# A change to a kernel

A Trainium2 kernel in raw Bass. Each change is traced through the code before it is run; then its result is given, and at the end why.

## The inputs

From the reference program:

~~~python
D_MODEL = 1024
BATCH = 1
SEQ = 256
DEPTH = 2
DEC_BATCH = 8
DEC_SEQ = 1
PAST_LEN = 2048
PAGE_SIZE = 128
N_EVEN = (DEPTH + 1) // 2
N_ODD = DEPTH // 2
SSD_HEAD_DIM = 64
SSD_HEADS = 16
D_SSD = SSD_HEADS * SSD_HEAD_DIM
SSD_GROUPS = 4
SSD_HEADS_PER_GROUP = SSD_HEADS // SSD_GROUPS
SSD_STATE = 128
SSD_CONV = 4
SSD_CHUNK = 128
SSD_CONV_DIM = D_SSD + 2 * SSD_GROUPS * SSD_STATE
DT_MIN = 0.001
DT_MAX = 0.1
GMLP_CHUNK = 128
GMLP_GROUPS = 8
D_GMLP = D_MODEL
GMLP_GROUP_DIM = D_GMLP // GMLP_GROUPS
IN_DIM = D_SSD + SSD_CONV_DIM + SSD_HEADS + 2 * D_GMLP
MIX_DIM = D_SSD + D_GMLP
D_CONF = D_MODEL
CONF_KERNEL = 31
D_FF = 2816
N_EXPERTS = 8
TOP_K = 2
RMS_EPS = 1e-6
LN_EPS = 1e-5
kernel_name = "hybrid_ssd_gmlp_conformer_moe_step"
~~~

The reference program's inputs, by name, type and shape:

~~~text
x_prompt: float32 [1, 256, 1024]
x_sample: float32 [8, 1, 1024]
state_ssm: float32 [1, 8, 16, 64, 128]
state_ssd_conv: float32 [1, 8, 3, 2048]
state_conf_conv: float32 [1, 8, 30, 1024]
norm_mix_even: float32 [1, 1024]
w_in_even: float32 [1, 1024, 5136]
ssd_conv_w: float32 [1, 4, 2048]
ssd_conv_b: float32 [1, 2048]
ssd_dt_bias: float32 [1, 16]
ssd_a_log: float32 [1, 16]
ssd_d: float32 [1, 16]
ssd_norm: float32 [1, 1024]
gmlp_ln_g: float32 [1, 1024]
gmlp_ln_b: float32 [1, 1024]
gmlp_w_s: float32 [1, 8, 128, 128]
gmlp_b_s: float32 [1, 8, 128]
w_out_even: float32 [1, 2048, 1024]
norm_ffn_even: float32 [1, 1024]
ffn_w_gate: float32 [1, 1024, 2816]
ffn_w_up: float32 [1, 1024, 2816]
ffn_w_down: float32 [1, 2816, 1024]
norm_mix_odd: float32 [1, 1024]
conf_w1: float32 [1, 1024, 2048]
conf_b1: float32 [1, 2048]
conf_dw_w: float32 [1, 31, 1024]
conf_dw_b: float32 [1, 1024]
conf_ln_g: float32 [1, 1024]
conf_ln_b: float32 [1, 1024]
conf_w2: float32 [1, 1024, 1024]
conf_b2: float32 [1, 1024]
norm_ffn_odd: float32 [1, 1024]
moe_router: float32 [1, 1024, 8]
moe_w_gate: float32 [1, 8, 1024, 2816]
moe_w_up: float32 [1, 8, 1024, 2816]
moe_w_down: float32 [1, 8, 2816, 1024]
final_norm: float32 [1024]
~~~

## The kernel

This version passes the check below. Parts that the changes do not touch are left out, as marked.

~~~python
from contextlib import ExitStack
import concourse.bass as bass
from concourse import mybir
F32 = mybir.dt.float32
I32 = mybir.dt.int32
ALU = mybir.AluOpType
ACT = mybir.ActivationFunctionType
AX = mybir.AxisListType
P = 128
D = 1024
DC = D // P
TP = 256
TS = 8
T = TP + TS
BLK = 3
ROWS = (P, P, TS)
XBC = 16
HEADS = 16
HD = 64
GR = 4
NST = 128
# ... lines 22 to 35 stand in the diff
NEG_BIG = -1e30
PARAMS = (("norm_mix_even", 8), ("ssd_conv_b", 16), ("ssd_norm", 8), ("gmlp_ln_g", 8), ("gmlp_ln_b", 8),
# ... lines 38 to 45 left out
def psum_tiles():
    out = []
    def add(name, *drained):
        out.append((name, drained))
# ... lines 50 to 120 left out
    add("lg", ("lg_ready", 2))
    for i in range(6):
# ... lines 123 to 128 stand in the diff
    RING = 7
    ctx = ExitStack()
    with ctx:
        def sb(name, cols, dt=F32, parts=P):
            return ctx.enter_context(nc.sbuf_tensor(name, [parts, cols], dt))
        sems = {}
        def sem(name):
            if name not in sems:
                sems[name] = ctx.enter_context(nc.semaphore(name))
            return sems[name]
# ... lines 139 to 141 left out
        ring = sb("ring", 4 * 6144)
# ... lines 143 to 146 left out
        ident = sb("ident", P)
        ones = sb("ones", P)
        upper = sb("upper", P)
        supper = sb("supper", P)
        negm = sb("negm", P)
# ... lines 152 to 158 stand in the diff
        bsrow = sb("bsrow", DC * P, parts=1)
        row16 = sb("row16", 16, parts=1)
        region = sb("region", 20800)
        def reg(at, n):
            return region[:, at:at + n]
# ... lines 164 to 216 left out
        CA0 = 7920
# ... lines 218 to 222 left out
        CC = reg(CA0 + 8240, DC * T).rearrange("p (c t) -> p c t", c=DC)
        crw = reg(CA0 + 10352, 1024)
        sgb = reg(CA0 + 11376, 2 * T).rearrange("p (s t) -> p s t", s=2)
        siluG = reg(CA0 + 11904, 2 * T).rearrange("p (s t) -> p s t", s=2)
# ... lines 227 to 241 stand in the diff
        m2 = rt[:, 72:96]
        mask = rt[:, 96:120]
        tmp24 = rt[:, 120:144]
        v12 = rt[:, 144:150]
# ... lines 246 to 264 stand in the diff
            return psum[NUM[name] % RING]
        def filled(eng, name):
            eng.wait_ge(sem("psum_full"), NUM[name] + 1)
# ... lines 268 to 272 left out
        NSM = len(small_steps)
        NBIG = len(big_steps)
        LAST_TILE = [("xbc", 4 * k + 3) for k in range(4)] + [(x, 4 * k + 3) for x in "vuz" for k in range(2)]
# ... lines 276 to 280 left out
        STEP = {}
# ... lines 282 to 287 left out
        SLOT_BASE = [arrived[f"w_slot{s}"] for s in range(4)]
        SLOT_USES = [len(range(s, LOADS, 4)) for s in range(4)]
        for s in range(4):
            sem(f"w_slot{s}")
# ... lines 292 to 298 left out
        bc = lambda ap, axis, shape: ap.unsqueeze(axis).broadcast_to(shape)
        block = ctx.enter_context(nc.Block())
        @block.sync
        def _(sp):
# ... lines 303 to 328 left out
            for s in small_steps + big_steps:
                n, slot, name, _ = STEP[s]
                dst = wview(s)
                if n == 0:
                    sp.wait_ge(sem("x_loaded"), 48)
# ... lines 334 to 336 left out
                elif n < NSM + 2:
                    sp.wait_ge(sem("fst_stored"), 16)
                    sp.wait_ge(sem("vrow_stored"), 16)
                    sp.wait_ge(sem("crow_stored"), 32)
# ... lines 341 to 361 left out
                for to, of in pieces:
                    sp.dma_start(to, of).then_inc(sem(name), 16)
# ... lines 364 to 366 left out
                if n == 2:
                    sp.dma_start(wrt[:, :].rearrange("p (c e) -> p c e", c=DC),
                                  i["moe_router"][0].rearrange("(c p) e -> p c e", p=P)).then_inc(sem("router_loaded"), 16)
                    sp.dma_start(bsrow[0:1, :], i["gmlp_b_s"].rearrange("a g t -> a (g t)")).then_inc(sem("bs_loaded"), 16)
                    sp.dma_start(o["ssd_conv_sample"][0, :, 0:2, :], i["state_ssd_conv"][0, :, 1:3, :]).then_inc(
# ... lines 372 to 403 stand in the diff
            order = [0]
            def then(ins):
                order[0] += 1
                ins.then_inc(sem("pool_step"), 1)
                pool.wait_ge(sem("pool_step"), order[0])
            then(g.memset(ident[:, :], 0.0))
            g.affine_select(out=ident[:, :], in_=ident[:, :], compare_op=ALU.not_equal, fill=1.0, base=0,
                            pattern=[[-1, P]], channel_multiplier=1).then_inc(sem("ident_ready"), 1)
            g.memset(ones[:, :], 1.0).then_inc(sem("ones_ready"), 1)
            then(g.memset(esel, 0.0))
            g.affine_select(out=esel.rearrange("h c (s m) -> h c s m", s=2),
                            in_=esel.rearrange("h c (s m) -> h c s m", s=2), compare_op=ALU.not_equal, fill=1.0,
                            base=0, pattern=[[-2, DC], [-1, 2], [0, HD]],
                            channel_multiplier=1).then_inc(sem("esel_ready"), 1)
            then(g.memset(bsel, 0.0))
            g.affine_select(out=bsel, in_=bsel, compare_op=ALU.not_equal, fill=1.0, base=0,
                            pattern=[[-1, TS], [0, P]], channel_multiplier=1).then_inc(sem("const_ready"), 1)
            then(g.memset(upper[:, :], 1.0))
            g.affine_select(out=upper[:, :], in_=upper[:, :], compare_op=ALU.is_ge, fill=0.0, base=0,
                            pattern=[[1, P]], channel_multiplier=-1).then_inc(sem("const_ready"), 1)
            then(g.memset(supper[:, :], 1.0))
            g.affine_select(out=supper[:, :], in_=supper[:, :], compare_op=ALU.is_gt, fill=0.0, base=0,
                            pattern=[[1, P]], channel_multiplier=-1).then_inc(sem("const_ready"), 1)
# ... lines 427 to 433 stand in the diff
                            pattern=[[0, DC], [-1, P]], channel_multiplier=1).then_inc(sem("wsn_ready"), 1)
# ... lines 435 to 443 left out
            def decay(b):
                pool.wait_ge(sem(f"st_loaded{b % 4}"), 16 * (b // 4 + 1))
                s = st[:, b % 4]
                g.tensor_tensor(s, s, bc(drv[:, :, 8 + b], 2, [P, DC, NST]), ALU.mult).then_inc(sem("st_decayed"), 1)
# ... lines 448 to 464 left out
            last.then_inc(sem("ctmp_ready"), 1)
            for n, c in enumerate(POOL_CHUNKS):
                pool.wait_ge(sem("ca_ready"), c + 1)
                dst = CC[:, c, 0:TP]
# ... lines 469 to 479 left out
            g.affine_select(out=ltm.rearrange("p (e j) -> p e j", e=EXP), in_=ltm.rearrange("p (e j) -> p e j", e=EXP),
                            compare_op=ALU.is_gt, fill=0.0, base=0, pattern=[[1, EXP], [-1, EXP]],
                            channel_multiplier=0).then_inc(sem("route_const"), 1)
# ... lines 483 to 488 stand in the diff
                pool.wait_ge(sem(f"st_stored{b}"), 32)
# ... lines 490 to 496 left out
        def _(act):
# ... lines 498 to 517 left out
            for k in range(2):
                filled(act, ("wsT", k))
                a.activation(wsT[:, 512 * k:512 * (k + 1)], tile(("wsT", k))[:, :], ACT.Copy).then_inc(
                    sem("wsT_ready"), 1)
            filled(act, "cbufT")
            a.activation(cbuf, tile("cbufT")[:, 0:384].rearrange("p (c k) -> p c k", c=XBC), ACT.Copy).then_inc(
                sem("cbuf_ready"), 1)
            for c in range(XBC + 2):
                if c < XBC:
                    filled(act, ("xbc", c))
                    a.activation(raw[:, c, 3:3 + T], tile(("xbc", c))[:, 0:T], ACT.Copy).then_inc(sem("raw_ready"), 1)
# ... lines 529 to 662 left out
            for k in range(2):
                filled(act, ("crw", k))
                a.activation(crw[0:38, 512 * k:512 * (k + 1)], tile(("crw", k))[0:38, :], ACT.Copy).then_inc(
# ... lines 666 to 688 left out
            for k in range(6):
                filled(act, ("xt2", k))
                n = ROWS[k // 2]
                a.activation(acc[0:n, k // 2, 512 * (k % 2):512 * (k % 2) + 512], tile(("xt2", k))[0:n, :],
                             ACT.Copy).then_inc(sem("acc_ready"), 1)
            for k in range(6):
# ... lines 695 to 697 left out
                n = ROWS[k // 2]
                a.activation(htok[0:n, k // 2, 512 * (k % 2):512 * (k % 2) + 512], tile(("ht", k))[0:n, :],
# ... lines 700 to 728 stand in the diff
                a.activation(ssum[0:n, k:k + 1], ssum[0:n, k:k + 1], ACT.Sqrt, scale=1.0 / D,
                             bias=eps[0:n, 0:1]).then_inc(sem("fin_root"), 1)
            yp = o["y_prompt"][0].rearrange("(k p) d -> p k d", p=P)
            for k in range(BLK):
                act.wait_ge(sem("out_ready"), k + 1)
                dst = yp[:, k] if k < 2 else o["y_sample"].rearrange("b s d -> (b s) d")
                act.dma_start(dst, acc[0:ROWS[k], k, :]).then_inc(sem("y_stored"), 16)
        @block.vector
        def _(dve):
            v = nc.vector
            order = [0]
            def then(ins):
                order[0] += 1
                ins.then_inc(sem("dve_step"), 1)
                dve.wait_ge(sem("dve_step"), order[0])
            def after(ins):
                order[0] += 1
                ins.then_inc(sem("dve_step"), 1)
            def reach():
                dve.wait_ge(sem("dve_step"), order[0])
# ... lines 749 to 761 left out
            for k in range(6):
# ... lines 763 to 765 left out
                v.tensor_copy(XT[:, 4 * (k % 2):4 * (k % 2) + 4, P * (k // 2):P * (k // 2) + n], src).then_inc(
# ... lines 767 to 1000 left out
                v.tensor_tensor(CC[:, c, :], CC[:, c, :], rstd[:, :], ALU.mult).then_inc(sem("cc_norm"), 1)
# ... lines 1002 to 1012 stand in the diff
            filled(dve, "lg")
# ... lines 1014 to 1016 left out
            dve.wait_ge(sem("route_const"), 2)
# ... lines 1018 to 1039 left out
            v.tensor_tensor(v12[:, 0:3], v12[:, 0:3], v12[:, 3:6], ALU.subtract).then_inc(sem("gate_diff"), 1)
# ... lines 1041 to 1049 left out
            after(v.tensor_copy(cnt, tile("pos")[:, 24:32]))
            v.tensor_scalar(posm, tile("pos")[:, 0:24], 1000.0, None, ALU.add).then_inc(sem("pos_ready"), 1)
# ... lines 1052 to 1119 stand in the diff
                dve.wait_ge(sem("fin_root"), k + 1)
                r = ssum[0:n, k:k + 1]
# ... lines 1122 to 1125 left out
        def _(pe):
            mm, tr = nc.tensor.matmul, nc.tensor.transpose
            turn = [0]
            def claim(name):
# ... lines 1130 to 1132 left out
                if n >= RING:
                    for s, value in TILES[n - RING][1]:
                        pe.wait_ge(sem(s), value)
# ... lines 1136 to 1138 left out
            def weights(step):
                _, _, name, value = STEP[step]
                pe.wait_ge(sem(name), value)
# ... lines 1142 to 1149 left out
            def stat(name, ready, first, SQ, c, n=DC):
# ... lines 1151 to 1153 left out
                pe.wait_ge(sem(ready), first + c + 1)
# ... lines 1155 to 1205 left out
            for k in range(4):
                ps = claim(("crow", k))
                for j in range(4):
                    ins = tr(ps[0:11, P * j:P * (j + 1)], raw[:, 4 * k + j, T - 8:T + 3], ident[:, :])
                done(ins)
            def sample_bc(k):
# ... lines 1212 to 1218 stand in the diff
                w = weights(("in", 4112 + 512 * s)).rearrange("p (c n) -> p c n", c=DC)
                for j in range(4):
# ... lines 1221 to 1457 left out
            for k in range(BLK):
                mm(ps[:, 8 * k:8 * k + 8], supper[:, :], mask[:, 8 * k:8 * k + 8], start=True, stop=k == 0)
                for b in range(k):
                    mm(ps[:, 8 * k:8 * k + 8], ones[:, :], mask[:, 8 * b:8 * b + 8], start=False, stop=b == k - 1)
            for b in range(BLK):
# ... lines 1463 to 1538 stand in the diff
        'gmlp_w_s', 'gmlp_b_s', 'w_out_even', 'norm_ffn_even', 'ffn_w_gate', 'ffn_w_up', 'ffn_w_down',
# ... lines 1540 to 1551 left out
    arrays, ins, outs = {}, {}, {}
# ... lines 1553 to 1555 left out
        ins[name] = nc.dram_tensor(f"in_{name}_dram", a.shape, _mybir.dt.from_np(a.dtype), kind="ExternalInput").ap()
# ... lines 1557 to 1561 left out
~~~

## The check

Each version is built for the chip and then run in the instruction-level simulator with its race detector on. The run must end, and the outputs must be finite and agree with the reference within bounds. A version can fail by a data race, a semaphore race, a deadlock, NaN or inf, wrong values, a read of memory that it has not written, or a refusal by the build. The simulator fills memory that was never written with NaN and refuses most reads of bytes that still belong to an earlier tile.

## Change 1, to the kernel above

~~~diff
--- before.py
+++ after.py
@@ -22,14 +22,23 @@
 FF = 2816
 FC = FF // P
 EXP = 8
-CAP = 112
-ROUNDS = 3
+SEQ_RANK = (0, 4, 1, 5, 2, 3, 6, 7)
+SEQ_CAP = (128, 64, 128, 64, 128, 128, 64, 64)
+STATIC = 7
+XROUNDS = 4
+PIECES = 24
+MSLOT = 3072
+QCH = 352
+QALL = 4 * QCH
+DBLK = ((0, 2), (2, 5), (5, 8), (8, 11))
+GATE_DONE = (2, 6, 12, 16)
+UP_DONE = (4, 8, 14, 18)
 KC = 31
 POOL_CHUNKS = (0,)
 PE_CHUNKS = (3, 6)
 DVE_CHUNKS = (1, 2, 4, 5, 7)
 DIAGS = 40
-ITEMS = EXP * ROUNDS
+ITEMS = 1 + EXP * XROUNDS
 LOADS = FF // 256
 RMS_EPS = 1e-6
 LN_EPS = 1e-5
@@ -123,6 +132,34 @@
         add(("ht", i), ("htok_ready", i + 1))
     add("pos", ("pos_ready", 1))
     return out
+def bank_uses():
+    at = [1, 1]
+    out = []
+    for s in range(EXP + 1):
+        cap = SEQ_CAP[min(s, EXP - 1)]
+        def use(*banks):
+            got = tuple(at[b - 4] if b in banks else None for b in (4, 5))
+            for b in banks:
+                at[b - 4] += 1
+            return got
+        item = {"start": tuple(at)}
+        if s:
+            item["selT"] = use(4)
+        item["T0"] = use(4) if cap == 64 else use(4, 5)
+        if s:
+            item["scat"] = use(4, 5)
+            use(4, 5)
+            use(4, 5)
+        item["T1"] = use(5) if cap == 64 else use(4, 5)
+        item["T2"] = use(4) if cap == 64 else use(4, 5)
+        item["gather"] = use(4, 5)
+        item["T3"] = use(5) if cap == 64 else use(4, 5)
+        out.append(item)
+    return out
+USES = bank_uses()
+STEP4 = USES[EXP]["start"][0] - USES[EXP - 1]["start"][0]
+STEP5 = USES[EXP]["start"][1] - USES[EXP - 1]["start"][1]
+MULS = [sum(4 * SEQ_CAP[k] // 64 for k in range(s)) for s in range(EXP + 1)]
 def build(nc, i, o):
     TILES = psum_tiles()
     NUM = {name: n for n, (name, _) in enumerate(TILES)}
@@ -152,7 +189,8 @@
         bselt = sb("bselt", TS * P, parts=TS)
         bsel = bselt[0:TS, :].rearrange("k (b m) -> k b m", b=TS)
         par = sb("par", 512)
-        iota = sb("iota", CAP)
+        iota = sb("iota", P)
+        iota64 = sb("iota64", P)
         rstd = sb("rstd", T)
         muS = sb("muS", T)
         eps = sb("eps", 2)
@@ -227,15 +265,19 @@
         ctail = reg(CA0 + 12432, 64)
         ptmp = siluG.rearrange("p s t -> p (s t)")[:, 0:2 * TP].rearrange("p (s t) -> p s t", s=2)
         htok = reg(0, 3072).rearrange("p (k d) -> p k d", k=BLK)
-        acc = reg(CA0, 3072).rearrange("p (k d) -> p k d", k=BLK)
-        ysb = reg(CA0 + 3072, 1024)
-        xg = reg(CA0 + 4096, DC * CAP).rearrange("p (c j) -> p c j", c=DC)
-        Sel = reg(CA0 + 4992, BLK * CAP).rearrange("p (k j) -> p k j", k=BLK)
-        SelG = reg(CA0 + 5328, BLK * CAP).rearrange("p (k j) -> p k j", k=BLK)
-        SelGT = reg(CA0 + 5664, BLK * P)
-        hact = reg(CA0 + 6048, 4 * CAP).rearrange("p (s f j) -> p s f j", s=2, f=2)
-        sgm = reg(CA0 + 6496, 4 * CAP).rearrange("p (s f j) -> p s f j", s=2, f=2)
-        rt = reg(CA0 + 6944, 1152)
+        act_sb = reg(3072, 2 * QALL).rearrange("p (r q) -> p r q", r=2)
+        fsq = reg(3072, 1024)
+        hTt = reg(5888, 2816)
+        hT128 = hTt.rearrange("p (b r j) -> p b r j", r=2, j=P)
+        hT64 = hTt[:, 0:1408].rearrange("p (b r j) -> p b r j", r=2, j=64)
+        acc = reg(8704, 3072).rearrange("p (k d) -> p k d", k=BLK)
+        ysb = reg(11776, 1024)
+        xg = reg(12800, 1024).rearrange("p (c j) -> p c j", c=DC)
+        Sel = reg(13824, BLK * P).rearrange("p (k j) -> p k j", k=BLK)
+        SelG = reg(14208, BLK * P).rearrange("p (k j) -> p k j", k=BLK)
+        SelGT = reg(14592, BLK * P)
+        sgm = reg(14976, 2 * QCH).rearrange("p (s j) -> p s j", s=2)
+        rt = reg(15680, 1408)
         L = rt[:, 0:24]
         rank = rt[:, 24:48]
         m1 = rt[:, 48:72]
@@ -246,19 +288,29 @@
         gt12 = rt[:, 150:162]
         valid = rt[:, 162:165]
         cnt = rt[:, 165:173]
-        nrf = rt[:, 173:176]
+        nrf = rt[:, 173:179]
         cmp1 = rt[:, 192:384]
         cmp2 = rt[:, 384:576]
         ltm = rt[:, 576:640]
         posm = rt[:, 640:664]
         gate = rt[:, 664:688]
-        NT = ITEMS + 2
+        NT = EXP + EXP * XROUNDS + 1
         ptab = rt[:, 700:700 + 3 * NT].rearrange("p (k n) -> p k n", k=BLK)
-        gtab = rt[:, 800:800 + 3 * NT].rearrange("p (k n) -> p k n", k=BLK)
-        ssum = rt[:, 900:903]
-        fgain = reg(CA0 + 8096, 1024)
-        fsq = reg(3072, 1024)
-        tint = sb("tint", 2, I32, parts=1)
+        gtab = rt[:, 830:830 + 3 * NT].rearrange("p (k n) -> p k n", k=BLK)
+        ssum = rt[:, 960:963]
+        eidx = rt[:, 964:972]
+        seqr = rt[:, 972:980]
+        capv = rt[:, 980:988]
+        key = rt[:, 988:996]
+        rank8 = rt[:, 996:1004]
+        ordf = rt[:, 1004:1012]
+        over = rt[:, 1012:1020]
+        pm = rt[:, 1020:1044]
+        gm = rt[:, 1044:1068]
+        perm = rt[:, 1072:1136]
+        pt1 = rt[:, 1136:1328]
+        fgain = reg(17088, 1024)
+        tint = sb("tint", 10, I32, parts=1)
         psum = [ctx.enter_context(nc.psum_tensor(f"ps{b}", [P, 512], F32)) for b in range(8)]
         STAT = psum[7]
         def tile(name):
@@ -372,32 +424,49 @@
                         sem("moved"), 16)
                     sp.dma_start(o["conf_conv_sample"][0, :, 0:29, :], i["state_conf_conv"][0, :, 1:30, :]).then_inc(
                         sem("moved"), 16)
-            def expert(e, t, first=False):
-                g = i["moe_w_gate"][0, bass.ds(e, 1)].rearrange("a (c p) n -> p (a c) n", p=P)
-                u = i["moe_w_up"][0, bass.ds(e, 1)].rearrange("a (c p) n -> p (a c) n", p=P)
-                d = i["moe_w_down"][0, bass.ds(e, 1)].rearrange("a (f p) n -> p (a f) n", p=P)
-                for k in range(LOADS):
-                    slot = k % 4
-                    last = k - 4 if k >= 4 else ((LOADS - 1 - k) // 4 * 4 + k) - LOADS
-                    if first and last < 0:
-                        filled(sp, LAST_TILE[last])
-                    else:
-                        sp.wait_ge(sem("w_used"), t * LOADS + (last + 1))
-                    dst = ring[:, 6144 * slot:6144 * (slot + 1)]
-                    for j, (to, of) in enumerate((
-                            (dst[:, 0:2048].rearrange("p (c n) -> p c n", c=DC), g[:, :, 256 * k:256 * (k + 1)]),
-                            (dst[:, 2048:4096].rearrange("p (c n) -> p c n", c=DC), u[:, :, 256 * k:256 * (k + 1)]),
-                            (dst[:, 4096:6144].rearrange("p (f n) -> p f n", f=2), d[:, 2 * k:2 * k + 2, :]))):
-                        sp.dma_start(to, of).then_inc(sem(f"w_slot{slot}"), 16)
-            expert(0, 0, first=True)
-            with sp.Fori(1, EXP) as e:
-                expert(e, e)
+            def expert(e, seq, begun=True):
+                g = i["moe_w_gate"][0, bass.ds(e, 1)].rearrange("a (c p) (r q) -> p (a c) r q", p=P, r=2)
+                u = i["moe_w_up"][0, bass.ds(e, 1)].rearrange("a (c p) (r q) -> p (a c) r q", p=P, r=2)
+                d = i["moe_w_down"][0, bass.ds(e, 1)].rearrange("a (b p) n -> p (a b) n", p=P)
+                def load_up(n, k):
+                    for m, w in ((0, g), (1, u)):
+                        for j in range(2):
+                            at = n + 2 * m + j
+                            slot = at % 8
+                            if begun or at >= 8:
+                                sp.wait_ge(sem("w_used"), seq * PIECES + (at - 7))
+                            dst = ring[:, MSLOT * slot:MSLOT * slot + 2816].rearrange("p (c r q) -> p c r q", c=4, r=2)
+                            for r in range(2):
+                                sp.dma_start(dst[:, :, r, :], w[:, 4 * j:4 * j + 4, r, QCH * k:QCH * (k + 1)]).then_inc(
+                                    sem(f"mw{slot}"), 16)
+                def load_down(n, k):
+                    b0, b1 = DBLK[k]
+                    for r in range(2):
+                        slot = (n + r) % 8
+                        if begun or n + r >= 8:
+                            sp.wait_ge(sem("w_used"), seq * PIECES + (n + r - 7))
+                        dst = ring[:, MSLOT * slot:MSLOT * slot + 1024 * (b1 - b0)].rearrange("p (b n) -> p b n", b=b1 - b0)
+                        sp.dma_start(dst, d[:, 11 * r + b0:11 * r + b1, :]).then_inc(sem(f"mw{slot}"), 32)
+                load_up(0, 0)
+                load_up(4, 1)
+                load_down(8, 0)
+                load_up(10, 2)
+                load_up(14, 3)
+                load_down(18, 1)
+                load_down(20, 2)
+                load_down(22, 3)
+            sp.wait_ge(sem("ord_ready"), 1)
+            def chosen(s):
+                return sp.value_load(tint[0:1, s], min_val=0, max_val=EXP - 1)
+            expert(chosen(slice(2, 3)), 0, False)
+            with sp.Fori(1, EXP) as s:
+                expert(chosen(bass.ds(s + 2, 1)), s)
             sp.wait_ge(sem("rounds_ready"), 1)
-            rounds = sp.value_load(tint[0:1, 1:2], min_val=1, max_val=ROUNDS)
+            rounds = sp.value_load(tint[0:1, 1:2], min_val=1, max_val=XROUNDS + 1)
             with sp.If(rounds > 1):
                 with sp.Fori(1, rounds) as r:
-                    with sp.Fori(0, EXP) as e:
-                        expert(e, r * EXP + e)
+                    with sp.Fori(0, EXP) as s:
+                        expert(chosen(bass.ds(s + 2, 1)), r * EXP + s)
         @block.gpsimd
         def _(pool):
             g = nc.gpsimd
@@ -427,7 +496,9 @@
             then(g.memset(negm[:, :], 0.0))
             g.affine_select(out=negm[:, :], in_=negm[:, :], compare_op=ALU.is_ge, fill=NEG_BIG, base=0,
                             pattern=[[1, P]], channel_multiplier=-1).then_inc(sem("const_ready"), 1)
-            g.iota(iota[:, :], pattern=[[1, CAP]], base=0, channel_multiplier=0,
+            g.iota(iota[:, :], pattern=[[1, P]], base=0, channel_multiplier=0,
+                   allow_small_or_imprecise_dtypes=True).then_inc(sem("const_ready"), 1)
+            g.iota(iota64[:, :], pattern=[[0, 2], [1, P // 2]], base=0, channel_multiplier=0,
                    allow_small_or_imprecise_dtypes=True).then_inc(sem("const_ready"), 1)
             pool.wait_ge(sem("ws_loaded"), 16)
             g.affine_select(out=wsn, in_=wsn, compare_op=ALU.is_ge, fill=0.0, base=0,
@@ -483,6 +554,11 @@
             then(g.memset(valid, 1.0))
             g.affine_select(out=valid[:, 2:3], in_=valid[:, 2:3], compare_op=ALU.is_gt, fill=0.0, base=TS,
                             pattern=[[0, 1]], channel_multiplier=-1).then_inc(sem("route_const"), 1)
+            g.iota(eidx, pattern=[[1, EXP]], base=0, channel_multiplier=0,
+                   allow_small_or_imprecise_dtypes=True).then_inc(sem("route_const"), 1)
+            for s in range(EXP):
+                g.memset(seqr[:, s:s + 1], float(SEQ_RANK[s])).then_inc(sem("route_const"), 1)
+                g.memset(capv[:, s:s + 1], float(SEQ_CAP[s])).then_inc(sem("route_const"), 1)
             pool.dma_start(fgain[:, :], i["final_norm"].rearrange("(a n) -> a n", a=1).broadcast_to([P, D])).then_inc(
                 sem("fgain_loaded"), 16)
             for b in range(4):
@@ -700,29 +776,65 @@
                              ACT.Copy).then_inc(sem("htok_ready"), 1)
             act.wait_ge(sem("gate_diff"), 1)
             a.activation(gt12[:, 0:3], v12[:, 0:3], ACT.Exp).then_inc(sem("gate_exp"), 1)
+            def moe_xg(cap, n4):
+                act.wait_ge(sem("t_full4"), n4 + 1)
+                a.activation(xg[:, 0:4, 0:cap], psum[4][:, 0:4 * cap].rearrange("p (c j) -> p c j", c=4),
+                             ACT.Copy).then_inc(sem("t_free4"), 1)
+            def moe_item(s, t):
+                cap = SEQ_CAP[s]
+                reps = cap // 64
+                used = PIECES * s + t * PIECES
+                def silu(k):
+                    act.wait_ge(sem("w_used"), used + GATE_DONE[k])
+                    for r in range(reps):
+                        n = MULS[s] + reps * k + r
+                        if n >= 2:
+                            act.wait_ge(sem("moe_mul"), t * 4 + (n - 1))
+                        a.activation(sgm[:, n % 2], psum[r if reps == 2 else k % 2][:, 0:QCH], ACT.Silu).then_inc(
+                            sem("moe_silu"), 1)
+                def columns(k):
+                    b0, b1 = DBLK[k]
+                    n4, n5 = USES[s][f"T{k}"]
+                    nb = b1 - b0
+                    if n4 is not None:
+                        act.wait_ge(sem("t_full4"), t * STEP4 + (n4 + 1))
+                        src = psum[4][:, 0:P * nb]
+                        if cap == P:
+                            a.activation(hT128[:, b0:b1, 0, :], src.rearrange("p (b j) -> p b j", b=nb), ACT.Copy).then_inc(
+                                sem("t_free4"), 1)
+                        else:
+                            a.activation(hTt[:, P * b0:P * b1], src, ACT.Copy).then_inc(sem("t_free4"), 1)
+                    if n5 is not None:
+                        act.wait_ge(sem("t_full5"), t * STEP5 + (n5 + 1))
+                        src = psum[5][:, 0:P * nb]
+                        if cap == P:
+                            a.activation(hT128[:, b0:b1, 1, :], src.rearrange("p (b j) -> p b j", b=nb), ACT.Copy).then_inc(
+                                sem("t_free5"), 1)
+                        else:
+                            a.activation(hTt[:, P * b0:P * b1], src, ACT.Copy).then_inc(sem("t_free5"), 1)
+                silu(0)
+                silu(1)
+                columns(0)
+                silu(2)
+                columns(1)
+                silu(3)
+                columns(2)
+                moe_xg(SEQ_CAP[min(s + 1, EXP - 1)], t * STEP4 + USES[s]["gather"][0])
+                columns(3)
+                act.wait_ge(sem("w_used"), used + PIECES)
+                width = 512 if cap == P else 256
+                a.activation(ysb[:, 0:width], psum[6][:, 0:width], ACT.Copy).then_inc(sem("ysb_lo"), 1)
+            moe_xg(SEQ_CAP[0], 0)
+            for s in range(STATIC):
+                moe_item(s, 0)
             act.wait_ge(sem("rounds_ready"), 1)
-            items = act.value_load(tint[0:1, 0:1], min_val=EXP, max_val=ITEMS)
-            act.wait_ge(sem("gathered"), 1)
-            a.activation(xg[:, 0:4], psum[4][:, 0:4 * CAP].rearrange("p (c j) -> p c j", c=4),
-                         ACT.Copy).then_inc(sem("xg_lo"), 1)
+            items = act.value_load(tint[0:1, 0:1], min_val=1, max_val=ITEMS)
             with act.Fori(0, items) as t:
-                for k in range(LOADS):
-                    act.wait_ge(sem("gu_full"), t * LOADS + (k + 1))
-                    act.wait_ge(sem("moe_act"), t * LOADS + max(k, 1))
-                    a.activation(sgm[:, k % 2], psum[k % 2][:, 0:2 * CAP].rearrange("p (f j) -> p f j", f=2),
-                                 ACT.Silu).then_inc(sem("moe_silu"), 1)
-                act.wait_ge(sem("gathered"), t + 2)
-                a.activation(xg[:, 0:4], psum[4][:, 0:4 * CAP].rearrange("p (c j) -> p c j", c=4),
-                             ACT.Copy).then_inc(sem("xg_lo"), 1)
-                act.wait_ge(sem("w_used"), t * LOADS + LOADS)
-                act.wait_ge(sem("scatter_full"), (t + 1) * 6)
-                a.activation(ysb[0:CAP, 0:512], psum[2][0:CAP, :], ACT.Copy).then_inc(sem("ysb_lo"), 1)
+                moe_item(STATIC, t)
             for k in range(BLK):
                 n = ROWS[k]
-                if k == 0:
-                    act.wait_ge(sem("moe_scatter"), items * 6 + 7)
-                else:
-                    act.wait_ge(sem("fin_sq"), k)
+                act.wait_ge(sem("t_free4"), items * STEP4 + (USES[EXP]["scat"][0] - STEP4 + k + 1))
+                act.wait_ge(sem("t_free5"), items * STEP5 + (USES[EXP]["scat"][1] - STEP5 + k + 1))
                 a.activation(fsq[0:n, :], acc[0:n, k, :], ACT.Square, accum_out=ssum[0:n, k:k + 1]).then_inc(
                     sem("fin_sq"), 1)
                 act.wait_ge(sem("fin_sq"), k + 1)
@@ -1002,11 +1114,7 @@
             residual(2, "w2", "conf_b2")
             norm(3, "norm_ffn_odd")
             after(v.memset(htok[:, 2, :], 0.0))
-            v.memset(SelGT[:, :], 0.0).then_inc(sem("moe_scatter"), 1)
-            v.memset(hact[:, :, :, :].rearrange("p s f j -> p (s f j)"), 0.0).then_inc(sem("moe_act"), 1)
-            v.memset(ysb[:, 0:512], 0.0).then_inc(sem("ysb_lo"), 1)
-            v.memset(ysb[:, 512:1024], 0.0).then_inc(sem("ysb_hi"), 1)
-            after(v.memset(rt[:, 700:900], -1000.0))
+            after(v.memset(rt[:, 700:953], -1000.0))
             then(v.memset(L, 0.0))
             v.memset(gtab.rearrange("p k n -> p (k n)"), 0.0).then_inc(sem("moe_zero"), 1)
             dve.wait_ge(sem("moe_zero"), 1)
@@ -1052,68 +1160,107 @@
             reach()
             dve.wait_ge(sem("pos_ready"), 1)
             then(v.tensor_tensor(posm, posm, mask, ALU.mult))
-            for r in range(ROUNDS):
-                after(v.tensor_scalar(ptab[:, :, 1 + EXP * r:1 + EXP * (r + 1)], k8(posm), -1000.0 - CAP * r, None,
-                                      ALU.add))
-                after(v.tensor_copy(gtab[:, :, 1 + EXP * r:1 + EXP * (r + 1)], k8(gate)))
-            then(v.tensor_reduce(nrf[:, 0:1], cnt, AX.X, ALU.max))
-            after(v.tensor_scalar(nrf[:, 1:2], nrf[:, 0:1], float(CAP), None, ALU.is_gt))
-            then(v.tensor_scalar(nrf[:, 2:3], nrf[:, 0:1], float(2 * CAP), 1.0, ALU.is_gt, ALU.add))
-            then(v.tensor_tensor(nrf[:, 0:1], nrf[:, 1:2], nrf[:, 2:3], ALU.add))
-            after(v.tensor_scalar(tint[0:1, 0:1], nrf[0:1, 0:1], float(EXP), None, ALU.mult))
+            k8a = lambda ap: bc(ap, 1, [P, EXP, EXP])
+            k8b = lambda ap: bc(ap, 2, [P, EXP, EXP])
+            ej = lambda ap: ap.rearrange("p (e j) -> p e j", e=EXP)
+            dve.wait_ge(sem("route_const"), 3 + 2 * EXP)
+            then(v.scalar_tensor_tensor(out=key, in0=cnt, scalar=8.0, in1=eidx, op0=ALU.mult, op1=ALU.subtract))
+            then(v.tensor_tensor(ej(pt1[:, 0:64]), k8a(key), k8b(key), ALU.is_gt))
+            then(v.tensor_reduce(rank8, ej(pt1[:, 0:64]), AX.X, ALU.add))
+            then(v.tensor_tensor(ej(perm), k8a(rank8), k8b(seqr), ALU.is_equal))
+            then(v.tensor_tensor(ej(pt1[:, 0:64]), ej(perm), k8a(eidx), ALU.mult))
+            then(v.tensor_reduce(ordf, ej(pt1[:, 0:64]), AX.X, ALU.add))
+            v.tensor_copy(tint[0:1, 2:10], ordf[0:1, :]).then_inc(sem("ord_ready"), 1)
+            pk = pt1.rearrange("p (k e j) -> p k e j", k=BLK, e=EXP)
+            for k in range(BLK):
+                after(v.tensor_tensor(pk[:, k], ej(perm), k8a(posm[:, 8 * k:8 * k + 8]), ALU.mult))
             reach()
-            v.tensor_copy(tint[0:1, 1:2], nrf[0:1, 0:1]).then_inc(sem("rounds_ready"), 1)
+            then(v.tensor_reduce(pm, pt1.rearrange("p (m j) -> p m j", j=EXP), AX.X, ALU.add))
+            then(v.tensor_scalar(ptab[:, :, 0:EXP], k8(pm), -1000.0, None, ALU.add))
+            def select(cap, at):
+                for b in range(BLK):
+                    ins = v.tensor_scalar(Sel[:, b, 0:cap], iota[:, 0:cap], ptab[:, b, at], None, ALU.is_equal)
+                ins.then_inc(sem("sel_ready"), 1)
+            select(SEQ_CAP[0], slice(0, 1))
+            for k in range(BLK):
+                after(v.tensor_tensor(pk[:, k], ej(perm), k8a(gate[:, 8 * k:8 * k + 8]), ALU.mult))
             reach()
-            def select(t):
+            then(v.tensor_reduce(gm, pt1.rearrange("p (m j) -> p m j", j=EXP), AX.X, ALU.add))
+            for r in range(XROUNDS + 1):
+                after(v.tensor_copy(gtab[:, :, EXP * r:EXP * (r + 1)], k8(gm)))
+            for r in range(XROUNDS):
+                after(v.scalar_tensor_tensor(out=ptab[:, :, EXP * (r + 1):EXP * (r + 2)], in0=k8(pm),
+                                             scalar=-1000.0 - 64.0 * r, in1=bc(capv, 1, [P, BLK, EXP]), op0=ALU.add,
+                                             op1=ALU.subtract))
+            then(v.tensor_tensor(ej(pt1[:, 0:64]), ej(perm), k8a(cnt), ALU.mult))
+            then(v.tensor_reduce(over, ej(pt1[:, 0:64]), AX.X, ALU.add))
+            then(v.tensor_tensor(over, over, capv, ALU.subtract))
+            then(v.tensor_reduce(nrf[:, 0:1], over, AX.X, ALU.max))
+            for r in range(XROUNDS):
+                after(v.tensor_scalar(nrf[:, 1 + r:2 + r], nrf[:, 0:1], 64.0 * r, None, ALU.is_gt))
+            reach()
+            then(v.tensor_reduce(nrf[:, 5:6], nrf[:, 1:1 + XROUNDS], AX.X, ALU.add))
+            after(v.tensor_scalar(tint[0:1, 0:1], nrf[0:1, 5:6], float(EXP), 1.0, ALU.mult, ALU.add))
+            reach()
+            v.tensor_scalar(tint[0:1, 1:2], nrf[0:1, 5:6], 1.0, None, ALU.add).then_inc(sem("rounds_ready"), 1)
+            reach()
+            def moe_xg(cap, n5):
+                dve.wait_ge(sem("t_full5"), n5 + 1)
+                v.tensor_copy(xg[:, 4:8, 0:cap], psum[5][:, 0:4 * cap].rearrange("p (c j) -> p c j", c=4)).then_inc(
+                    sem("t_free5"), 1)
+            def gates_turned(n4):
+                dve.wait_ge(sem("t_full4"), n4 + 1)
+                v.tensor_copy(SelGT[:, :], psum[4][:, 0:BLK * P]).then_inc(sem("t_free4"), 1)
+            def scattered(n4, n5):
+                for k in range(BLK):
+                    n = ROWS[k]
+                    lo, hi = acc[0:n, k, 0:512], acc[0:n, k, 512:1024]
+                    dve.wait_ge(sem("t_full4"), n4 + (k + 1))
+                    v.tensor_tensor(lo, lo, psum[4][0:n, :], ALU.add).then_inc(sem("t_free4"), 1)
+                    dve.wait_ge(sem("t_full5"), n5 + (k + 1))
+                    v.tensor_tensor(hi, hi, psum[5][0:n, :], ALU.add).then_inc(sem("t_free5"), 1)
+            def moe_item(s, t):
+                cap = SEQ_CAP[s]
+                reps = cap // 64
+                used = PIECES * s + t * PIECES
+                def multiply(k):
+                    dve.wait_ge(sem("w_used"), used + UP_DONE[k])
+                    for r in range(reps):
+                        n = MULS[s] + reps * k + r
+                        dve.wait_ge(sem("moe_silu"), t * 4 + (n + 1))
+                        v.tensor_tensor(act_sb[:, r, QCH * k:QCH * (k + 1)], sgm[:, n % 2],
+                                        psum[2 + (r if reps == 2 else k % 2)][:, 0:QCH], ALU.mult).then_inc(
+                            sem("moe_mul"), 1)
+                multiply(0)
+                if s:
+                    gates_turned(t * STEP4 + USES[s]["selT"][0])
                 for b in range(BLK):
-                    ins = v.tensor_scalar(Sel[:, b, :], iota[:, :], ptab[:, b, bass.ds(t + 1, 1)], None, ALU.is_equal)
-                ins.then_inc(sem("sel_ready"), 1)
-            def gather_out():
-                v.tensor_copy(xg[:, 4:8], psum[5][:, 0:4 * CAP].rearrange("p (c j) -> p c j", c=4)).then_inc(
-                    sem("xg_hi"), 1)
-            def select_gates(t):
-                for b in range(BLK):
-                    ins = v.tensor_scalar(SelG[:, b, :], iota[:, :], ptab[:, b, bass.ds(t, 1)],
-                                          gtab[:, b, bass.ds(t, 1)], ALU.is_equal, ALU.mult)
+                    own = slice(s, s + 1) if s < STATIC else bass.ds(t + STATIC, 1)
+                    ins = v.tensor_scalar(SelG[:, b, :], (iota if cap == P else iota64)[:, :], ptab[:, b, own],
+                                          gtab[:, b, own], ALU.is_equal, ALU.mult)
                 ins.then_inc(sem("selg_ready"), 1)
-            def scatter(t):
-                dve.wait_ge(sem("selgT_full"), t + 1)
-                v.tensor_copy(SelGT[0:CAP, :], psum[4][0:CAP, 0:BLK * P]).then_inc(sem("selgT_ready"), 1)
-                for k in range(6):
-                    n = ROWS[k // 2]
-                    dve.wait_ge(sem("scatter_full"), t * 6 + (k + 1))
-                    dst = acc[0:n, k // 2, 512 * (k % 2):512 * (k % 2) + 512]
-                    v.tensor_tensor(dst, dst, psum[5 + k % 2][0:n, :], ALU.add).then_inc(sem("moe_scatter"), 1)
-            items = dve.value_load(tint[0:1, 0:1], min_val=EXP, max_val=ITEMS)
+                select(SEQ_CAP[min(s + 1, EXP - 1)], slice(s + 1, s + 2) if s < STATIC else bass.ds(t + EXP, 1))
+                multiply(1)
+                if s:
+                    scattered(t * STEP4 + USES[s]["scat"][0], t * STEP5 + USES[s]["scat"][1])
+                multiply(2)
+                multiply(3)
+                moe_xg(SEQ_CAP[min(s + 1, EXP - 1)], t * STEP5 + USES[s]["gather"][1])
+                dve.wait_ge(sem("w_used"), used + PIECES)
+                if cap == P:
+                    ins = v.tensor_copy(ysb[:, 512:1024], psum[7][:, :])
+                else:
+                    ins = v.tensor_copy(ysb[:, 256:512], psum[6][:, 256:512])
+                ins.then_inc(sem("ysb_hi"), 1)
             dve.wait_ge(sem("acc_ready"), 6)
-            select(0)
-            dve.wait_ge(sem("gathered"), 1)
-            gather_out()
+            moe_xg(SEQ_CAP[0], 0)
+            for s in range(STATIC):
+                moe_item(s, 0)
+            items = dve.value_load(tint[0:1, 0:1], min_val=1, max_val=ITEMS)
             with dve.Fori(0, items) as t:
-                for k in range(LOADS):
-                    if k == 0:
-                        select_gates(t)
-                    dve.wait_ge(sem("moe_silu"), t * LOADS + (k + 1))
-                    if k >= 2:
-                        dve.wait_ge(sem("w_used"), t * LOADS + (k - 1))
-                    v.tensor_tensor(hact[:, k % 2], sgm[:, k % 2],
-                                    psum[k % 2][:, 2 * CAP:4 * CAP].rearrange("p (f j) -> p f j", f=2),
-                                    ALU.mult).then_inc(sem("moe_act"), 1)
-                    if k == 3:
-                        dve.wait_ge(sem("moe_scatter"), t * 6 + 1)
-                        scatter(t)
-                    if k == 7:
-                        dve.wait_ge(sem("gathered"), t + 1)
-                        select(t + 1)
-                dve.wait_ge(sem("gathered"), t + 2)
-                gather_out()
-                dve.wait_ge(sem("w_used"), t * LOADS + LOADS)
-                dve.wait_ge(sem("scatter_full"), (t + 1) * 6)
-                v.tensor_copy(ysb[0:CAP, 512:1024], psum[3][0:CAP, :]).then_inc(sem("ysb_hi"), 1)
-            select_gates(items)
-            dve.wait_ge(sem("moe_scatter"), items * 6 + 1)
-            scatter(items)
-            dve.wait_ge(sem("moe_scatter"), items * 6 + 7)
+                moe_item(STATIC, t)
+            gates_turned(items * STEP4 + (USES[EXP]["selT"][0] - STEP4))
+            scattered(items * STEP4 + (USES[EXP]["scat"][0] - STEP4), items * STEP5 + (USES[EXP]["scat"][1] - STEP5))
             dve.wait_ge(sem("fgain_loaded"), 16)
             for k in range(BLK):
                 n = ROWS[k]
@@ -1212,7 +1359,7 @@
                 for b in range(2):
                     if k == 0 and b == 0:
                         pe.wait_ge(sem("sbc_ready"), 2)
-                        pe.wait_ge(sem("const_ready"), 5)
+                        pe.wait_ge(sem("const_ready"), 6)
                     ps = claim(("BC", 2 * k + b))
                     done(mm(ps[:, :], bsel[:, k, :], sBC[:, 512 * b:512 * (b + 1)], start=True, stop=True))
             for s in range(2):
@@ -1463,76 +1610,125 @@
                 ins = mm(ps[:, 24:32], ones[:, :], mask[:, 8 * b:8 * b + 8], start=b == 0, stop=b == BLK - 1)
             done(ins)
             assert turn[0] == len(TILES)
-            def gather(value):
+            def gather(cap, value, n4, n5):
                 pe.wait_ge(sem("sel_ready"), value)
-                for c in range(DC):
-                    for b in range(BLK):
-                        ins = mm(psum[4 + c // 4][:, CAP * (c % 4):CAP * (c % 4 + 1)], htok[:, b, P * c:P * (c + 1)],
-                                 Sel[:, b, :], start=b == 0, stop=b == BLK - 1)
-                ins.then_inc(sem("gathered"), 1)
-            def scatter(t):
-                pe.wait_ge(sem("selg_ready"), t + 1)
-                pe.wait_ge(sem("xg_lo"), t + 1)
+                for half, n in enumerate((n4, n5)):
+                    if not isinstance(n, int) or n:
+                        pe.wait_ge(sem(f"t_free{4 + half}"), n)
+                    for c in range(4):
+                        d = 4 * half + c
+                        for b in range(BLK):
+                            ins = mm(psum[4 + half][:, cap * c:cap * (c + 1)], htok[:, b, P * d:P * (d + 1)],
+                                     Sel[:, b, 0:cap], start=b == 0, stop=b == BLK - 1)
+                    ins.then_inc(sem(f"t_full{4 + half}"), 1)
+            def turn_gates(value, n4):
+                pe.wait_ge(sem("selg_ready"), value)
+                pe.wait_ge(sem("t_free4"), n4)
                 for b in range(BLK):
-                    ins = tr(psum[4][0:CAP, P * b:P * (b + 1)], SelG[:, b, :], ident[:, :])
-                ins.then_inc(sem("selgT_full"), 1)
-            def scatter_rows(t):
-                pe.wait_ge(sem("selgT_ready"), t + 1)
-                pe.wait_ge(sem("ysb_lo"), t + 1)
-                pe.wait_ge(sem("ysb_hi"), t + 1)
-                pe.wait_ge(sem("xg_hi"), t + 1)
-                for k in range(6):
-                    b, n = k // 2, ROWS[k // 2]
-                    if k >= 2:
-                        pe.wait_ge(sem("moe_scatter"), t * 6 + k)
-                    mm(psum[5 + k % 2][0:n, :], SelGT[0:CAP, P * b:P * b + n],
-                       ysb[0:CAP, 512 * (k % 2):512 * (k % 2) + 512], start=True, stop=True).then_inc(
-                        sem("scatter_full"), 1)
-            def up(t, k):
-                w = ring[:, 6144 * (k % 4):6144 * (k % 4 + 1)]
-                pe.wait_ge(sem(f"w_slot{k % 4}"), t * (48 * SLOT_USES[k % 4]) + (SLOT_BASE[k % 4] + 48 * (k // 4 + 1)))
-                pe.wait_ge(sem("moe_act"), t * LOADS + max(k, 1))
-                for m in range(2):
-                    wm = w[:, 2048 * m:2048 * (m + 1)].rearrange("p (c n) -> p c n", c=DC)
-                    for f in range(2):
-                        at = CAP * (2 * m + f)
-                        for c in range(DC):
-                            ins = mm(psum[k % 2][:, at:at + CAP], wm[:, c, P * f:P * (f + 1)], xg[:, c, :],
-                                     start=c == 0, stop=c == DC - 1)
-                ins.then_inc(sem("gu_full"), 1)
-            def down(t, k):
-                w = ring[:, 6144 * (k % 4) + 4096:6144 * (k % 4 + 1)].rearrange("p (f n) -> p f n", f=2)
-                pe.wait_ge(sem("moe_act"), t * LOADS + (k + 2))
-                if k == 0:
-                    pe.wait_ge(sem("ysb_lo"), t + 1)
-                    pe.wait_ge(sem("ysb_hi"), t + 1)
-                for f in range(2):
-                    for h in range(2):
-                        ins = mm(psum[2 + h][0:CAP, :], hact[:, k % 2, f, :], w[:, f, 512 * h:512 * (h + 1)],
-                                 start=k == 0 and f == 0, stop=k == LOADS - 1 and f == 1)
-                ins.then_inc(sem("w_used"), 1)
+                    ins = tr(psum[4][:, P * b:P * (b + 1)], SelG[:, b, :], ident[:, :])
+                ins.then_inc(sem("t_full4"), 1)
+            def scatter(cap, value, selT, n4, n5):
+                pe.wait_ge(sem("ysb_lo"), value)
+                pe.wait_ge(sem("ysb_hi"), value)
+                pe.wait_ge(sem("t_free4"), selT + 1)
+                for b in range(BLK):
+                    n = ROWS[b]
+                    for h, at in enumerate((n4, n5)):
+                        pe.wait_ge(sem(f"t_free{4 + h}"), at + b)
+                        if cap == P:
+                            ins = mm(psum[4 + h][0:n, :], SelGT[:, P * b:P * b + n], ysb[:, 512 * h:512 * (h + 1)],
+                                     start=True, stop=True)
+                        else:
+                            ins = mm(psum[4 + h][0:n, :], SelGT[64 * h:64 * h + 64, P * b:P * b + n],
+                                     ysb[64 * h:64 * h + 64, 0:512], start=True, stop=True)
+                        ins.then_inc(sem(f"t_full{4 + h}"), 1)
+            def moe_item(s, t):
+                cap = SEQ_CAP[s]
+                reps = cap // 64
+                first = MULS[s]
+                def piece(n):
+                    slot = n % 8
+                    pe.wait_ge(sem(f"mw{slot}"), t * 96 + 32 * (3 * s + n // 8 + 1))
+                    return ring[:, MSLOT * slot:MSLOT * (slot + 1)]
+                def up(k, n):
+                    count = first + reps * k if reps == 2 else first + max(k - 1, 0)
+                    for m in range(2):
+                        if count:
+                            pe.wait_ge(sem(("moe_silu", "moe_mul")[m]), t * 4 + count)
+                        for j in range(2):
+                            w = piece(n + 2 * m + j)[:, 0:2816].rearrange("p (c r q) -> p c r q", c=4, r=2)
+                            for c in range(4):
+                                for r in range(2):
+                                    if cap == P:
+                                        out = psum[2 * m + r][:, 0:QCH]
+                                    else:
+                                        out = psum[2 * m + k % 2][64 * r:64 * r + 64, 0:QCH]
+                                    ins = mm(out, xg[:, 4 * j + c, 0:cap], w[:, c, r, :], start=j + c == 0,
+                                             stop=j + c == 4)
+                            ins.then_inc(sem("w_used"), 1)
+                def turn_act(k):
+                    b0, b1 = DBLK[k]
+                    pe.wait_ge(sem("moe_mul"), t * 4 + (first + reps * (k + 1)))
+                    for bank, at, step in ((4, USES[s][f"T{k}"][0], STEP4), (5, USES[s][f"T{k}"][1], STEP5)):
+                        if at is None:
+                            continue
+                        pe.wait_ge(sem(f"t_free{bank}"), t * step + at)
+                        for b in range(b0, b1):
+                            ins = tr(psum[bank][:, P * (b - b0):P * (b - b0 + 1)],
+                                     act_sb[:, bank - 4 if cap == P else 0, P * b:P * (b + 1)], ident[:, :])
+                        ins.then_inc(sem(f"t_full{bank}"), 1)
+                def down(k, n):
+                    b0, b1 = DBLK[k]
+                    for bank, at, step in ((4, USES[s][f"T{k}"][0], STEP4), (5, USES[s][f"T{k}"][1], STEP5)):
+                        if at is not None:
+                            pe.wait_ge(sem(f"t_free{bank}"), t * step + (at + 1))
+                    if k == 0 and s:
+                        pe.wait_ge(sem("ysb_lo"), t + s)
+                        pe.wait_ge(sem("ysb_hi"), t + s)
+                    for r in range(2):
+                        w = piece(n + r)[:, 0:1024 * (b1 - b0)].rearrange("p (b n) -> p b n", b=b1 - b0)
+                        for b in range(b0, b1):
+                            for h in range(2):
+                                if cap == P:
+                                    out, lhsT = psum[6 + h][:, :], hT128[:, b, r, :]
+                                else:
+                                    out, lhsT = psum[6][64 * h:64 * h + 64, :], hT64[:, b, r, :]
+                                ins = mm(out, lhsT, w[:, b - b0, 512 * h:512 * (h + 1)], start=b + r == 0,
+                                         stop=b + r == 11)
+                        ins.then_inc(sem("w_used"), 1)
+                pe.wait_ge(sem("t_free4"), t * STEP4 + ((USES[s - 1]["gather"][0] if s else 0) + 1))
+                pe.wait_ge(sem("t_free5"), t * STEP5 + ((USES[s - 1]["gather"][1] if s else 0) + 1))
+                up(0, 0)
+                if s:
+                    turn_gates(t + s, t * STEP4 + USES[s]["selT"][0])
+                up(1, 4)
+                turn_act(0)
+                if s:
+                    scatter(SEQ_CAP[s - 1], t + s, t * STEP4 + USES[s]["selT"][0], t * STEP4 + USES[s]["scat"][0],
+                            t * STEP5 + USES[s]["scat"][1])
+                down(0, 8)
+                up(2, 10)
+                turn_act(1)
+                up(3, 14)
+                turn_act(2)
+                down(1, 18)
+                gather(SEQ_CAP[min(s + 1, EXP - 1)], t + (s + 2), t * STEP4 + USES[s]["gather"][0],
+                       t * STEP5 + USES[s]["gather"][1])
+                turn_act(3)
+                down(2, 20)
+                down(3, 22)
             for s, value in [x for _, dr in TILES[-RING:] for x in dr]:
                 pe.wait_ge(sem(s), value)
+            gather(SEQ_CAP[0], 1, 0, 0)
+            for s in range(STATIC):
+                moe_item(s, 0)
             pe.wait_ge(sem("rounds_ready"), 1)
-            items = pe.value_load(tint[0:1, 0:1], min_val=EXP, max_val=ITEMS)
-            gather(1)
+            items = pe.value_load(tint[0:1, 0:1], min_val=1, max_val=ITEMS)
             with pe.Fori(0, items) as t:
-                pe.wait_ge(sem("xg_lo"), t + 1)
-                pe.wait_ge(sem("xg_hi"), t + 1)
-                for k in range(LOADS):
-                    up(t, k)
-                    if k >= 1:
-                        down(t, k - 1)
-                    if k == 2:
-                        scatter(t)
-                    if k == 4:
-                        scatter_rows(t)
-                    if k == 8:
-                        pe.wait_ge(sem("moe_scatter"), t * 6 + 7)
-                        gather(t + 2)
-                down(t, LOADS - 1)
-            scatter(items)
-            scatter_rows(items)
+                moe_item(STATIC, t)
+            after = items * STEP4 + (USES[EXP]["selT"][0] - STEP4)
+            turn_gates(items + STATIC, after)
+            scatter(SEQ_CAP[STATIC], items + STATIC, after, after + 1, items * STEP5 + (USES[EXP]["scat"][1] - STEP5))
 STATS = ("norm0", "lnv_mean", "lnv_var", "norm1", "norm2", "lnc_mean", "lnc_var", "norm3")
 _INS = ['x_prompt', 'x_sample', 'state_ssm', 'state_ssd_conv', 'state_conf_conv', 'norm_mix_even', 'w_in_even',
         'ssd_conv_w', 'ssd_conv_b', 'ssd_dt_bias', 'ssd_a_log', 'ssd_d', 'ssd_norm', 'gmlp_ln_g', 'gmlp_ln_b',
~~~

### Trace

1. Hunks in order.
 - Constants: CAP/ROUNDS become SEQ_RANK, SEQ_CAP, STATIC=7, XROUNDS=4, PIECES=24, MSLOT=3072, QCH=352, DBLK, GATE_DONE and UP_DONE; ITEMS=33.
 - `bank_uses` numbers the uses of banks 4 and 5; STEP4 and STEP5 derive from it.
 - `iota` widens and `iota64` is new. The region map moves (act_sb, hTt, acc, ysb, xg, Sel*, sgm, rt, fgain) and `tint` grows to 10.
 - SP: eight slots with semaphores mw0..7, plus `ord_ready` and expert order read from `tint`.
 - Pool: iota64, eidx, seqr and capv. PE waits const_ready 6.
 - ACT, DVE, PE: item loops on t_full4/5, t_free4/5, moe_silu, moe_mul, w_used, ysb_lo/hi.

2. Region. htok 0–3072, act_sb 3072–5888, hTt 5888–8704, acc 8704–11776, ysb to 12800, xg to 13824, Sel 14208, SelG 14592, SelGT 14976, sgm 15680, rt 17088, fgain 18112. None overlap except fsq over act_sb, used only at the end. CC is 16160–18272, so rt now reaches into it. Could Pool's memsets of ltm hit a live CC? The old fgain (16016–17040) already lay over CC, and no wait on another engine stands between the ltm select and its DMA. Its guard must therefore be in the omitted lines before that select. Whether it precedes the ltm memset is not shown. DVE's memsets follow `residual(2, "w2", ...)`.

3. rt. NT=8+32+1=41, 3·41=123: ptab 700–823, gtab 830–953, memset 700–953. ssum 960, eidx 964, up to ordf 1012, over 1020, pm, gm 1068, perm 1072–1136, pt1 1136–1328 ≤ 1408. nrf 173–179 ends before cmp1 at 192. Highest column read: t=32, `bass.ds(t + EXP, 1)`=40, within 41.

4. Order. key=8·cnt−e is distinct per expert. rank8[e] counts larger keys, and perm[s,j] tests rank8[j]==seqr[s]. Ranks 0–3 get cap 128. route_const: 1+1+1+16=19=`3 + 2 * EXP`. Worst overflow: 264−128=136 needs 3 rounds; the fifth largest count is at most 528/5=105, overflow 41. Four rounds suffice. Each dependent DVE step uses `then` or a `reach()` before the read; the gate products overwrite pt1 only after pm's reduce has been waited for.

5. SP and ring. 8·3072=4·6144. Up piece 4·2·352=2816; down at most 3·1024. Pieces: ups 0–3, 4–7, down 8–9, ups 10–13, 14–17, downs 18–23; PE consumes the same order. Piece 8 waits w_used 1, i.e. piece 0 used. At seq 1, piece 0 waits 24−7=17, piece 16 of item 0, the same slot. mw: two 16s or one 32 each; the Trainium skill's DMA page allows a larger multiple of 16 and says only the full count means landed. PE waits 32(3s+n//8+1). Two DMAs of one piece share the semaphore, but only their sum is waited on. Is the first load too early over old weights? `ord_ready` follows DVE's read of tile pos, the last tile. PE matmuls complete in order, so the old readers are done.

6. Round count. items=1+8·nr, and SP issues 8+8·nr experts; 7+items matches. Last seq with nr=3: 31; PE s=7, t=24 gives 31.

7. Bank counters. Item 0: T0 (4,5) at (1,1), T1 2, T2 3, gather 4, T3 5, next start (6,6). Item 1 (cap 64): selT 6, T0 bank 4 at 7, scatter bank 4 at 8–10 and bank 5 at 6–8, T1 bank 5 at 9, T2 bank 4 at 11, gather (12,10), T3 bank 5 at 11, next (13,12). PE's turn_gates, turn_act, scatter, gather calls follow this order. STEP4=7, STEP5=6. Item 6 is cap 64 too, so `USES[s - 1]["gather"]` plus t·STEP stays exact. t_free4 is raised by both ACT and DVE: does one wait admit either? PE waits every count before the next write to the bank, so the increments are serial.

8. gate/up banks. cap 128: k=1 of item 0 waits silu 2 and mul 2, both banks free. cap 64: k=2 waits first+1, so bank k%2 is drained. GATE_DONE 2, 6, 12, 16 and UP_DONE 4, 8, 14, 18 match the piece numbers. sgm[n%2] is reused after mul n−2; MULS[7]=44 and 4t keep parity.

9. Deadlock. PE's scatter needs columns(0), which follows only silu(1) and up(1). DVE's scattered follows multiply(1), also earlier. turn_act(1) needs scattered; columns(1) needs silu(2), hence up(2), which precedes it. In cap-128 items turn_act(2) needs columns(1). Gather needs columns(2) after silu(3), hence up(3), earlier. turn_act(3) needs both moe_xg copies in cap-128 items and DVE's in cap-64 items; DVE's follows multiply(3). No cycle.

10. Accumulation. Up: start j+c==0, stop j+c==4. Down: start only at b=r=0, stop only at b=10, r=1. cap 64 interleaves two groups in one bank at partitions 0–63 and 64–127, which are separate quadrants. The cap-64 scatter's two row halves go to banks 4 and 5, so different row tiles do not share a bank.

11. Values, cap 64. act_sb partition 64r+j transposes to column 64r+j of its block, matching hT64[b, r, j]. iota64 repeats 0–63, so SelGT rows 64–127 equal rows 0–63 and pair with `ysb[64 * h:64 * h + 64, 0:512]`. Extra rounds subtract capv+64r, giving 0–63. const_ready now reaches 6 before PE's early wait, so iota64 is written before DVE reads it.

12. Reuse. SelG is rewritten after gates_turned waited t_full4. Sel is rewritten after multiply(0), behind the previous gather. xg is rewritten after gather, behind up(3). ysb is rewritten after w_used +24, behind scatter. acc's read-modify-write in the next item is ordered through t_free, PE and t_full. acc's final read waits the last t_free4/5.

13. ysb drain, cap 64. ACT runs `psum[6][:, 0:width]`, width 256, while DVE runs `v.tensor_copy(ysb[:, 256:512], psum[6][:, 256:512])`, both released by w_used +24. Nothing orders them, and they share the bank and all quadrants. The Trainium skill's PSUM page says two engines' reads in one bank and quadrant collide even at disjoint columns. No byte is written by either in PSUM, and the ysb columns are disjoint, so a detector based on conflicting bytes stays quiet. Whether this detector counts read against read is not shown.

14. Unshown: `value_load` at a register offset. The offsets 2..9 lie inside the tint row, all written before ord_ready.

15. Weighing. Counts, layout and order agree over the first, middle and last items. The riskiest new access is the shared bank 6 read of step 13; disjoint columns, both reads, behind `used + PIECES`, make no byte conflict, but it is a real collision hazard. Next is rt over CC. The forecast is a pass, with a bank conflict as the main alternative.

Verdict before the run: it passes the check (chance of passing: 68 in 100).

### Result

The version failed with a data race.

~~~text
PsumBankConflict: PSUM bank conflict (core 0): Activation READ(ps6) and the earlier DVE READ(ps6) both use PSUM bank 6, partitions 0-31, and nothing orders them: the earlier instruction is DVE instruction #647 and engine Activation is only synchronized with DVE instructions through #646.
Prior Instruction I-3253 : DVE TensorCopy wait:S[w_used]>=48 out=[dt.float32@region_set+12032:[[20800, 128], [1, 256]]] in=[dt.float32@ps6_set+256:[[512, 128], [1, 256]]]  update:S[ysb_hi]++1
Current Instruction I-1729 : ACT Activation wait:S[w_used]>=48 out=[dt.float32@region_set+11776:[[20800, 128], [1, 256]]] in=[dt.float32@ps6_set:[[512, 128], [1, 256]], 0, 1, 0] func=ActivationFunctionType.Copy  update:S[ysb_lo]++1
~~~

## Trying a fix

Step 13 found this fault. At `w_used` 48, the end of item 1 (`cap` 64), ACT reads ps6 columns 0–255 and DVE, instruction #647, columns 256–511. The detector counts read against read, so with both drains on the same quadrants of bank 6 one must follow the other; DVE can await this item's `ysb_lo`.

~~~diff
--- before.py
+++ after.py
@@ -1251,4 +1251,5 @@
                     ins = v.tensor_copy(ysb[:, 512:1024], psum[7][:, :])
                 else:
+                    dve.wait_ge(sem("ysb_lo"), t + (s + 1))
                     ins = v.tensor_copy(ysb[:, 256:512], psum[6][:, 256:512])
                 ins.then_inc(sem("ysb_hi"), 1)
~~~

ACT raises `ysb_lo` once per item, so `t + (s + 1)` is 2 for item 1 and 8 + t in the loop. ACT's drain waits for nothing that follows DVE's, so no cycle arises, and PE already awaits both counts before rewriting bank 6. Cap-128 drains use separate banks. The remaining risk is a fault in the extra rounds, the final values or rt over CC that the early stop hid. Chance of passing: 84 in 100.

The patched version deadlocked.

~~~text
DeadlockException: Deadlock detected!
simulate(): machine quiescent with 10 timeline(s) still parked — deadlock:
  Core 0: DVE waits for PE, PE waits for DVE.
  The program has branches, so an instruction said to be still to come may never run.
  Core 0: DVE is stuck at I-3621 (TensorTensor, kernel.py:1219): t_full4 (Sem228) is 63 and must be >= 64. PE I-8310 (Matmult, kernel.py:1643) would add 1, but PE is stuck at it; 1 more instruction would add to it.
  Core 0: PE is stuck at I-8310 (Matmult, kernel.py:1643): t_free4 (Sem229) is 62 and must be >= 63. DVE I-3621 (TensorTensor, kernel.py:1219) would add 1, but DVE is stuck at it; 2 more instructions would add to it.
  Core 0: SP is stuck at I-8336 (EventSemaphore): barrier_Pool_Activation_PE_DVE_SP_release (Sem97) is 0 and must be >= 1. PL I-8339 (EventSemaphore) would add 4, but comes 3 instructions after I-8325, where PL is stuck.
[cut]
~~~

### A second try, on top of the first

The bank 6 conflict is gone; a miscount it hid now shows. The starts of bank 4 run 1, 6, 13, 22, 29, 38, 47, 54, 61, so with `items` 1 `after` is 61. PE's `turn_gates` raises `t_full4` to 62 and DVE's copy `t_free4` to 62. PE scatters at `after + 1`: block 0 raises `t_full4` to 63, block 1 waits `t_free4` 63. DVE takes `USES[EXP]["scat"][0]`, 63, which counts a T0 that the tail does not run, and waits 64. Change 1 wrote that base in DVE's last `scattered` and in ACT's final wait, whose last value, 66, exceeds the 65 reached. Both have to drop one; bank 5, base 54, agrees since a cap-64 T0 uses bank 4 alone. Correcting the waiters keeps PE's order. The message's end is cut.

~~~diff
--- before.py
+++ after.py
@@ -834,5 +834,5 @@
             for k in range(BLK):
                 n = ROWS[k]
-                act.wait_ge(sem("t_free4"), items * STEP4 + (USES[EXP]["scat"][0] - STEP4 + k + 1))
+                act.wait_ge(sem("t_free4"), items * STEP4 + (USES[EXP]["selT"][0] - STEP4 + k + 2))
                 act.wait_ge(sem("t_free5"), items * STEP5 + (USES[EXP]["scat"][1] - STEP5 + k + 1))
                 a.activation(fsq[0:n, :], acc[0:n, k, :], ACT.Square, accum_out=ssum[0:n, k:k + 1]).then_inc(
@@ -1262,5 +1262,5 @@
                 moe_item(STATIC, t)
             gates_turned(items * STEP4 + (USES[EXP]["selT"][0] - STEP4))
-            scattered(items * STEP4 + (USES[EXP]["scat"][0] - STEP4), items * STEP5 + (USES[EXP]["scat"][1] - STEP5))
+            scattered(items * STEP4 + (USES[EXP]["selT"][0] - STEP4 + 1), items * STEP5 + (USES[EXP]["scat"][1] - STEP5))
             dve.wait_ge(sem("fgain_loaded"), 16)
             for k in range(BLK):
~~~

With `items` 1 DVE now waits `t_full4` 63, 64 and 65, which PE's three blocks give, and ACT waits `t_free4` 63, 64 and 65, each raised by DVE's add on that block of acc. The bank 5 counts stay. What remains is the final norm and the output values, not yet checked, but their printed order is sound. Chance of passing: 88 in 100.

The patched version passed the check.

The passing run confirms both patches together: bank 6's two drains are ordered, and the tail's counts are met. Both faults are cured. The deadlock's counts belong to `items` = 1, so the extra rounds, where `t` exceeds 0, were not exercised. The tail's corrected counts were therefore run for that one value of `items` only.

## Why change 1 failed

The rule for the first fault is on the Trainium skill's PSUM page: two engines may not access one bank and 32-partition quadrant at once, reads against reads and disjoint columns included. Both cap-64 drains spanned all four quadrants, and their only common signal, `w_used`, came from PE and released them together. Before the change, ACT drained `psum[2]` and DVE `psum[3]`, so the drains used different banks; cap-128 items still do so.

On a chip, reads that overlap raise `PSUM_COLLISION`, and the page reports mostly wrong data for colliding readers. No chip run was made.

The rule for the second fault: a wait may ask only for counts that are reached without anything the waiter issues after that wait. `bank_uses` counts one use per claim inside an item, and the tail is not a full item, so it must be counted by what it runs. Before the change DVE's `scatter` served both loop and tail on counts of six per item, with no skipped use in between.

The trace in hindsight. Step 13 found the pair, quoted the rule and left open whether this detector counts read against read. Step 15 weighed it wrongly: it called the pair "a real collision hazard" and still forecast a pass because there was no byte conflict. By the rule that step 13 had quoted, the unordered pair was a fault whatever bytes it touched.

Step 12 is also false where it says that acc's final read waits for the last `t_free4`: the wait asked for one more than can come. Step 7 recounts only the items. Step 9 looked for cycles only inside them, so its "No cycle" is false for the kernel as a whole: PE and DVE wait for each other in the tail.

To carry over. When two engines may access PSUM at the same time, check that they use different banks or 32-partition quadrants, or that waits order one access after the other; disjoint columns do not help, even for two reads. Where wait values come from a table of bank uses, recount the tail that skips one of the uses.
